# A change to a kernel

A Trainium2 kernel in Tile. Each change is traced through the code before it is run; then its result is given, and at the end why.

## The inputs

From the reference program:

~~~python
D_MODEL = 2048
BATCH = 1
SEQ = 256
DEPTH = 2
DEC_BATCH = 8
DEC_SEQ = 8
PAST_LEN = 2048
PAGE_SIZE = 128
A_HEADS = 8
A_HEAD_DIM = D_MODEL // 16
A_WIDTH = A_HEADS * A_HEAD_DIM
MOBA_BLOCK = 256
MOBA_TOPK = 3
MOBA_Q_CHUNK = 32
REL_BUCKETS = 32
REL_MAX_DIST = 128
B_HEADS = 4
B_HEAD_DIM = D_MODEL // 8
B_WIDTH = B_HEADS * B_HEAD_DIM
MLSTM_CHUNK = 64
C_WIDTH = D_MODEL
CONV_K = 3
N_EVEN = (DEPTH + 1) // 2
N_ODD = DEPTH // 2
EVEN_SPLITS = (A_WIDTH,) * 4 + (B_WIDTH,) * 5 + (B_HEADS, B_HEADS)
EVEN_IN = sum(EVEN_SPLITS)
EVEN_MIX = A_WIDTH + B_WIDTH
ODD_IN = 4 * C_WIDTH
ALPHA = (2.0 * DEPTH) ** 0.25
BETA = (8.0 * DEPTH) ** -0.25
LN_EPS = 1e-5
kernel_name = 'moba_mlstm_shortconv_deepnorm_step'
~~~

The reference program's inputs, by name, type and shape:

~~~text
x_prompt: float32 [1, 256, 2048]
x_sample: float32 [8, 8, 2048]
cache_k: float32 [1, 160, 128, 8, 128]
cache_v: float32 [1, 160, 128, 8, 128]
page_table: int32 [8, 16]
state_C: float32 [1, 8, 4, 256, 256]
state_n: float32 [1, 8, 4, 256]
state_m: float32 [1, 8, 4]
state_conv: float32 [1, 8, 2, 2048]
w_in_even: float32 [1, 2048, 9224]
w_out_even: float32 [1, 2048, 2048]
mlstm_gate_bias: float32 [1, 8]
mlstm_norm_g: float32 [1, 1024]
rel_bias: float32 [8, 32]
w_in_odd: float32 [1, 2048, 8192]
w_out_odd: float32 [1, 2048, 2048]
conv_w: float32 [1, 3, 2048]
ln_g: float32 [2, 2048]
ln_b: float32 [2, 2048]
~~~

## The kernel

This version passes the check below. Parts that the changes do not touch are left out, as marked.

~~~python
import math
from contextlib import ExitStack
import concourse.bass as bass
import concourse.tile as tile
from concourse import mybir
from concourse._compat import with_exitstack
F32 = mybir.dt.float32
F32R = mybir.dt.float32r
I32 = mybir.dt.int32
AF = mybir.ActivationFunctionType
OP = mybir.AluOpType
AX = mybir.AxisListType
PSUM = bass.MemoryType.PSUM
DRAM = bass.MemoryType.DRAM
D = 2048
T = 256
NB = 8
NS = 8
N = T + NB * NS
KT = D // 128
AH = 8
BH = 4
DK = 256
# ... lines 24 to 31 left out
C_ID, C_CM, C_SM, C_LT, C_OB, C_END = 0, 128, 256, 320, 384, 392
S_LG, S_LB, S_NG, S_CW, S_GB, S_M0, S_REL, S_HIST, S_END = 0, 32, 64, 72, 120, 122, 130, 138, 394
HOLD = "hold"
# ... lines 35 to 43 stand in the diff
def _free(ap, off, dims):
    return bass.AP(tensor=ap.tensor, offset=ap.offset + off, ap=[list(ap.ap[0])] + [list(d) for d in dims])
# ... lines 46 to 55 stand in the diff
            self.spend(engine, fixed + rate * n)
            return fn(out, *a, **k)
        return call
class Metered:
    def __init__(self, plan, engine, obj, fixed, rate):
        self.__dict__.update(plan=plan, engine=engine, obj=obj, cost=(fixed, rate))
    def __getattr__(self, name):
        return self.plan.metered(self.engine, getattr(self.obj, name), *self.cost)
class Chain:
    def __init__(self, plan):
        self.plan = plan
        self.queue = []
        self.urgent = []
        self.done = set()
        self.names = set()
        self.held = False
        self.t = 0.0
    def add(self, name, gen):
        self.names.add(name)
        self.queue.append((name, gen, self.plan.t))
    def add_urgent(self, name, gen):
        self.urgent.append((name, gen, self.plan.t))
    def step(self, paced=False):
        while self.queue or self.urgent:
            if self.urgent and not self.held:
                self.queue[0:0] = self.urgent
                self.urgent = []
            name, gen, t = self.queue[0]
            t = max(t, self.t)
            if paced and (t > self.plan.pe + SLACK or self.plan.dve > self.plan.pe + LATE):
                return False
            self.plan.t = t
            try:
                self.held = next(gen) is HOLD
                self.t = self.plan.t
                return True
            except StopIteration:
                self.t = self.plan.t
                self.held = False
                self.done.add(name)
                self.queue.pop(0)
        return False
    def until(self, name):
        while name not in self.done:
            assert self.queue or self.urgent, name
            self.step()
    def flush(self):
        while self.step():
            pass
@with_exitstack
def trunk_kernel(ctx, tc, x_in, kc, vc, pages, cst_in, seg_in, hot_in, small_in, c0_in, n0_in, w_in,
# ... lines 107 to 121 stand in the diff
    px = ctx.enter_context(tc.tile_pool(name="px", bufs=1))
    st = ctx.enter_context(tc.tile_pool(name="st", bufs=1))
    ps = ctx.enter_context(tc.tile_pool(name="ps", bufs=1, space=PSUM))
# ... lines 125 to 132 stand in the diff
    cst = pc.tile([128, C_END], F32, name="cst")
    small = pc.tile([128, S_END], F32, name="small")
    pt = pc.tile([1, NB * NPG], I32, name="pt")
    eps = pc.tile([128, 1], F32, name="eps")
    ones = pc.tile([128, 128], F32, name="ones")
# ... lines 138 to 141 left out
    onb = cst[:, C_OB:C_OB + 8]
    Xh = px.tile([128, KT, N], F32R, name="Xh")
    Xl = px.tile([128, KT, N], F32R, name="Xl")
    M = px.tile([128, KT, N], F32, name="M")
    def split(h, l, src):
        act(h, src, AF.Copy)
# ... lines 148 to 157 stand in the diff
        def __init__(self, load, pe, post=None, before=None, pre=None, split=split):
            self.load, self.pe, self.post = load, pe, post
            self.before, self.pre = before, pre
            self.group = 1
            self.split = split
    def lin_load(ct, half):
        def f(raw):
            nc.sync.dma_start(raw, w_in[ct, half])
        return f
    in_banks = []
    def lin_pe(lt, half):
# ... lines 169 to 179 stand in the diff
                c = slice(k * 128, k * 128 + 128)
                xh, xl = lt.x(kt)
# ... lines 182 to 203 stand in the diff
                            c = slice(k * 128, k * 128 + 128)
                            o = lt.ps[:, :N]
                            xh, xl = lt.x(kt)
# ... lines 207 to 217 stand in the diff
    warm = b_bank()
    for _ in range(13):
        mm(warm[:, :128], lhsT=ones, rhs=ones, start=True, stop=True)
    def x_load(a, b):
        nc.sync.dma_start(M[:, a:b, :], x_in[:, a:b, :])
    pa = tc.tile_pool(name="pa", bufs=1)
    pa_ = pa.__enter__()
# ... lines 225 to 234 stand in the diff
    qT = M[:, 8:16, 0:T]
    kT = p1_.tile([128, AH, N], F32, name="kT")
    vp = p1_.tile([128, 2, AH, 128], F32, name="vp")
    early = pa_.tile([128, 2048 + 128], F32, name="S", tag="S", bufs=2)
    hot = early[:32, 0:1024]
    rel = dr.tile([8, 512], F32, name="rel")
    def bias_rows():
        r = b_bank()
        mm(r[:8, :512], lhsT=small[:32, S_REL:S_REL + 8], rhs=hot[:, :512], start=True, stop=True)
        yield HOLD
        row = early[:8, 1024:1536]
        dve.tensor_tensor(row, r[:8, :512], hot[:8, 512:1024], op=OP.add)
        nc.gpsimd.dma_start(rel, row)
        for hf in range(2):
            for j in range(4):
                nc.gpsimd.dma_start(dt15[32 * j:32 * j + 32, hf, :],
                                    bass.AP(tensor=rel.tensor, offset=rel.offset + 512 * (4 * hf + j) + 120,
                                            ap=[[0, 4], [1, 8], [1, 136]]))
        dve.tensor_tensor(om[:, 4:8], onb[:, 0:4], onb[:, 4:8], op=OP.add)
        dve.tensor_scalar(om[:, 4:8], om[:, 4:8], 1.0, -NEG, op0=OP.subtract, op1=OP.mult)
        yield
    def post_q(h):
        def f(p):
            act(qT[:, h, :], p[:, :T], AF.Copy)
            dve.tensor_copy(qs[:, h, :], p[:, T:])
        return f
    k_seen = [0]
    def post_k(h):
        def f(p):
            act(kT[:, h, :], p, AF.Copy)
            dve.tensor_copy(ks[:, h, :], p[:, T:])
            nc.gpsimd.dma_start(k_out[h], kT[:, h, :])
            k_seen[0] += 1
        return f
    def post_v(h):
        def f(p):
            if h >= 2:
                B.until(f"v{h - 2}")
# ... lines 273 to 279 stand in the diff
        t = b_bank()
        transpose(t[:, 0:128], v[:, 0:128], ident)
        transpose(t[:, 128:256], v[:, 128:256], ident)
        transpose(t[:64, 256:384], v[:, 256:320], ident)
        yield HOLD
        c = slice(h * 128, h * 128 + 128)
        act(vp[:, :, h, :], t[:, :256].rearrange("p (j d) -> p j d", j=2), AF.Copy)
        dve.tensor_copy(vs[:, c], t[:64, 256:384])
        yield
    def sigmoid(p, out, last=None):
        act(out, p, AF.Abs)
        act(out, out, AF.Exp, scale=-1.0)
        act(out, out, AF.Ln, bias=1.0)
# ... lines 293 to 297 left out
    def gate_tile():
        return podd["p"].tile([128, N], F32, name="sg", tag="sg", bufs=2) if podd else pa_.tile([128, N], F32, name="sg", tag="sg")
    def post_ga(h):
        def g(p):
# ... lines 302 to 317 stand in the diff
        dve.tensor_reduce(st4[:, 0:1], S[:, 0:128], axis=AX.X, op=OP.max, negate=True)
        dve.tensor_reduce(st4[:, 1:2], S[:, 128:384], axis=AX.X, op=OP.max, negate=True)
        yield
        act(S[:, 0:128], S[:, 0:128], AF.Exp, bias=st4[:, 0:1], accum_out=st4[:, 2:3])
        act(S[:, 128:384], S[:, 128:384], AF.Exp, bias=st4[:, 1:2], accum_out=st4[:, 3:4])
        yield
        dve.reciprocal(st4[:, 4:6], st4[:, 2:4])
# ... lines 325 to 346 stand in the diff
    def page(b, j):
        return nc.sync.value_load(pt[0:1, b * NPG + j:b * NPG + j + 1], min_val=0, max_val=NPOOL - 1)
    def k_load(u, blk, b4):
# ... lines 350 to 355 left out
    def v_load(u, b4, pp):
        def f(raw):
            r = raw.rearrange("p (g f) -> p g f", g=2)
            for j in range(2):
                n = page(4 * u.quad + b4, 2 * pp + j)
# ... lines 361 to 379 stand in the diff
        d = dt15[:, u.half, :]
        bias = bass.AP(tensor=d.tensor, offset=d.offset + 7, ap=[list(d.ap[0]), [0, 8], [-1, 8]])
        dve.scalar_tensor_tensor(w, o[:, :64].rearrange("p (b k) -> p b k", b=8), SCALE, bias, op0=OP.mult, op1=OP.add)
        m = om[:, 4 - 4 * u.quad:12 - 4 * u.quad]
        dve.tensor_tensor(w, w, m[:, :, None].to_broadcast([128, 8, 8]), op=OP.add)
        yield
    def k_item(u, blk, b4):
        def pe(raw, between):
            if b4 == 0:
                u.kps[blk] = kv_bank()
# ... lines 390 to 397 stand in the diff
            if blk == 7:
# ... lines 399 to 408 stand in the diff
        S, G = u.S, u.G
        d = dt15[:, u.half, :]
        dve.tensor_tensor(S[:, 1920:2048], S[:, 1920:2048], _rev(d, 135, 128), op=OP.add)
        w = pa_.tile([128, 64], F32, name="w", tag="w")
        w2 = pa_.tile([128, 64], F32, name="w2", tag="w2")
# ... lines 414 to 455 left out
    def p_group(u, g):
# ... lines 457 to 463 left out
        PT = pa_.tile([128, 4, 128], F32, name="PT", tag="PT", bufs=3)
        act(PT, t.rearrange("p (j c) -> p j c", c=128), AF.Copy)
        u.PT[g] = PT
        A.done.add(f"pt{u.n}.{g}")
        yield
    def v_item(u, g, b4, pp):
        def pre():
            if (g, b4, pp) == (0, 0, 0):
                u.v = kv_bank()
# ... lines 473 to 488 stand in the diff
        def post():
            if u.n:
                A.until(f"out{u.n - 1}")
            O = pa_.tile([128, 4, 128], F32, name="O", tag="O")
            act(O, u.v.rearrange("p (b d) -> p b d", b=4), AF.Identity, scale=u.rinv[:, 0:1])
            A.add_urgent(f"out{u.n}", v_out_task(u, O))
        return Item(v_load(u, b4, 2 * g + pp), pe, post if (g, b4, pp) == (3, 3, 1) else None, pre=pre, split=False)
    def v_out_task(u, O):
# ... lines 497 to 512 left out
        m = M[:, 4 * u.half:4 * u.half + 4, T + 32 * u.quad:T + 32 * u.quad + 32]
        dve.tensor_tensor(m, m, own, op=OP.mult)
        yield
# ... lines 516 to 525 stand in the diff
        ml.ST = ml.p.tile([128, 448], F32, name="dt", tag="dt")[:, 0:N]
        ml.seg = ml.p.tile([128, 3, DK], F32, name="hn", tag="hn").rearrange("p j d -> p (j d)")[0:4, 0:2 * N]
        ml.n0 = ml.p.tile([128, BH, 2, NB], F32, name="n0")
        nc.gpsimd.dma_start(ml.seg, seg_in)
# ... lines 530 to 541 stand in the diff
        ml.on = ml.p.tile([128, 8], F32R, name="on")
        act(ml.on, onb, AF.Copy)
        nc.gpsimd.memset(ml.qw, 0.0)
        nc.gpsimd.memset(ml.vn[:, :, 256:257], 1.0)
        nc.gpsimd.memset(ml.vn[:, :, 257:258], 0.0)
    def post_gate(p):
        P2 = ml.p
# ... lines 549 to 556 left out
        act(t, t, AF.Exp, scale=-1.0)
        act(t, t, AF.Ln, bias=1.0)
# ... lines 559 to 584 left out
        ml.de = P2.tile([4, 16], F32, name="de", tag="de")
# ... lines 586 to 591 left out
    def row(i, n=128):
# ... lines 593 to 607 left out
    def post_qm(hd, kt):
        def f(p):
            if kt == 0:
                if hd >= 1:
                    B.until(f"read{hd - 1}")
                qm[hd] = ml.p.tile([128, 2, N], F32, name="qm", tag="qm")
            act(qm[hd][:, kt, :], p, AF.Copy)
        return f
    def post_km(hd, kt):
# ... lines 617 to 625 stand in the diff
        for j, (c, n) in enumerate(TOK):
            transpose(t[:n, j * 128:j * 128 + 128], km[hd][:, kt, c:c + n], ident)
        yield HOLD
        c = slice(kt * 128, kt * 128 + 128)
        w = lambda j: ml.AT[:TOK[j][1], j, 4 + hd:5 + hd]
        act(ml.ks[:64, c], t[:64, 256:384], AF.Identity, scale=w(2))
        for j in range(2):
            act(ml.kw[:, j, c], t[:, j * 128:j * 128 + 128], AF.Identity, scale=w(j))
# ... lines 634 to 671 stand in the diff
        mm(t[:, N:N + 64], lhsT=row(hd), rhs=ml.wint, start=True, stop=True)
        for kt in range(2):
            mm(t[:, N + 64 + 8 * kt:N + 72 + 8 * kt], lhsT=ml.ks[:, kt * 128:kt * 128 + 128], rhs=ml.on,
               start=True, stop=True)
        yield HOLD
# ... lines 677 to 685 left out
        for kt in range(2):
# ... lines 687 to 690 left out
        for kt in range(2):
# ... lines 692 to 700 left out
        for kt in range(2):
            mm(t[:, 0:256], lhsT=k[:, kt, 0:128], rhs=q[:, kt, 0:256], start=kt == 0, stop=kt == 1)
        for kt in range(2):
            mm(t[:, 256:384], lhsT=k[:, kt, 128:256], rhs=q[:, kt, 128:256], start=kt == 0, stop=kt == 1)
        for kt in range(2):
            mm(t[:64, 384:448], lhsT=k[:, kt, 256:320], rhs=q[:, kt, 256:320], start=kt == 0, stop=kt == 1)
        B.done.add(f"read{hd}")
        yield HOLD
# ... lines 709 to 723 stand in the diff
            elif j == 1:
# ... lines 725 to 755 stand in the diff
            dve.reciprocal(sm[:n, 4 + j:5 + j], sm[:n, j:j + 1])
            dve.tensor_scalar(hn[:n, j, :], t[:n, 0:256], sm[:n, 4 + j:5 + j], None, op0=OP.mult)
# ... lines 758 to 762 left out
        act(rs, var, AF.Ln, bias=eps)
        act(rs, rs, AF.Exp, scale=-0.5)
# ... lines 765 to 786 left out
        for kt in range(2):
# ... lines 788 to 821 left out
    def ln_tile(layer, pool, load, residual):
        def shifted(ft):
            x = residual(ft)
            dve.scalar_tensor_tensor(x, x, ALPHA, ln.c, op0=OP.mult, op1=OP.subtract)
# ... lines 826 to 832 stand in the diff
                    dve.scalar_tensor_tensor(r, x, ALPHA, p, op0=OP.mult, op1=OP.add)
                    t = a_bank()
                    mm(t[:, :N], lhsT=ones, rhs=r, start=True, stop=True)
                    act(ln.c, t[:, :N], AF.Copy, scale=float(KT))
                    dve.tensor_tensor(r, r, ln.c, op=OP.subtract)
                    dve.tensor_copy(ln.s[:, 0, :], r)
                    act(ln.s[:, 1, :], r, AF.Square)
                    shifted(1)
                else:
                    dve.tensor_tensor(r, x, p, op=OP.add)
                    ln.q = pool.tile([128, N], F32, name="lnq", tag="lnq", bufs=2)
                    act(ln.q, r, AF.Square)
                    if ft < KT - 1:
                        dve.tensor_tensor(ln.s[:, 0, :], ln.s[:, 0, :], r, op=OP.add)
                        dve.tensor_tensor(ln.s[:, 1, :], ln.s[:, 1, :], ln.q, op=OP.add)
                h, l = X2["h"][:, ft, :N], X2["l"][:, ft, :N]
                if layer == 0:
                    g = small[:, S_LG + ft:S_LG + ft + 1]
                    act(h, r, AF.Identity, scale=g)
# ... lines 852 to 857 stand in the diff
        return make
    def ln_finish(pool):
        ta, tb = a_bank(), b_bank()
        for t, a, b in ((ta, ln.s[:, 0, :], M[:, KT - 1, :]), (tb, ln.s[:, 1, :], ln.q)):
            mm(t[:, :N], lhsT=ones, rhs=a, start=True, stop=False)
# ... lines 863 to 868 left out
        act(y, var, AF.Ln, bias=eps)
        act(y, y, AF.Exp, scale=-0.5)
# ... lines 871 to 883 left out
    def mark_before(its, fn):
        its[0].before = fn
        return its
    def split_x(first, last):
        for n in range(first, last):
            kt = OUT_ORDER[n]
            split(Xh[:, n, :], Xl[:, n, :], M[:, kt, :])
    ct = 0
    def take(n):
        nonlocal ct
        r = list(range(ct, ct + n))
# ... lines 895 to 901 stand in the diff
             ("w", 1, 1), ("w", 2, 1)]
    begun = []
    def first_load(raw):
        begun.append(raw)
# ... lines 906 to 921 left out
    def load_8(raw, load=lin_load(cq[0], 1)):
        x_load(8, 12)
        load(raw)
    def load_12(raw, load=lin_load(cq[2], 1)):
        load(raw)
        x_load(12, 16)
        for t, src in ((small, small_in), (pt, pages), (hot, hot_in), (cst, cst_in)):
            nc.sync.dma_start(t, src)
    items += group_items(first[:3], 4)
    for it in items[:3]:
# ... lines 932 to 950 stand in the diff
            if step[0] == "h":
# ... lines 952 to 1001 stand in the diff
        for u in X2["U"]:
# ... lines 1003 to 1012 stand in the diff
    class Late:
        def tile(self, *a, **k):
            return podd["p"].tile(*a, **k)
    late = Late()
# ... lines 1017 to 1036 stand in the diff
        B.until("stats")
        t = late.tile([128, N], F32, name="z", tag="z", bufs=3)
        e = late.tile([128, 2], F32, name="ze", tag="ze", bufs=3)
        act(e, p[:, N:N + 2], AF.Copy)
        dve.scalar_tensor_tensor(t, ln.mean, e[:, 0:1], p[:, :N], op0=OP.mult, op1=OP.subtract)
# ... lines 1042 to 1085 left out
    def post_b(ft):
        def f(p):
            sg = odd.pop(("m", ft))
            t, a = normed(p)
            dve.scalar_tensor_tensor(sg, t, a, sg, op0=OP.subtract, op1=OP.mult)
            split(Xh[:, ft, :], Xl[:, ft, :], sg)
            ln_norm(ft, ln.mean, ln.y)
            ln_affine(0, ft, M[:, ft, :])
        return f
# ... lines 1095 to 1108 stand in the diff
            its[0].before = lambda: nc.scalar.preload_act_table_set("natural_log_exp_and_others")
        items += its
    assert ct == N_TILES
# ... lines 1112 to 1116 left out
    def ahead(limit):
        nonlocal n_load, n_split, splits
        while True:
            moved = False
            if n_load < len(items) and (n_load < RAW or n_load - RAW in freed):
                raws[n_load] = st.tile([128, 1024], F32, name="raw", tag="raw", bufs=RAW)
# ... lines 1123 to 1127 left out
            elif n_split < n_load and n_split < limit:
# ... lines 1129 to 1133 left out
                elif splits < used_up + HL:
# ... lines 1135 to 1138 left out
                    ready[n_split] = freed[n_split] = plan.t
                    hls[n_split] = (h, l)
                    n_split += 1
                    splits += 1
                    moved = True
# ... lines 1144 to 1152 stand in the diff
        for f, t in pending:
            plan.t = t
            f = f()
            if callable(f):
                again.append((f, plan.t))
        pending = again
    ahead(HL)
    i = 0
    while i < len(items):
        it = items[i]
# ... lines 1163 to 1173 left out
        plan.t = max(ready[i + n] for n in range(g))
# ... lines 1175 to 1178 left out
        end = plan.pe
# ... lines 1180 to 1193 left out
    finish = ln_finish(late)
    next(finish)
    total, sh, sl = (late.tile([128, N], t, name=n, tag=n) for n, t in (("lst", F32), ("lsh", F32R), ("lsl", F32R)))
    dve.tensor_tensor(total, ln.s[:, 0, :], M[:, KT - 1, :], op=OP.add)
    split(sh, sl, total)
# ... lines 1199 to 1205 stand in the diff
        mm(t, lhsT=X2["eye"], rhs=X2["l"][:, ft, :N], start=False, stop=False)
        mm(t, lhsT=X2["minus"], rhs=sh, start=False, stop=False)
        mm(t, lhsT=X2["minus"], rhs=sl, start=False, stop=True)
# ... lines 1209 to 1253 left out
def kernel(x_prompt, x_sample, cache_k, cache_v, page_table, state_C, state_n, state_m, state_conv,
# ... lines 1255 to 1286 left out
    for step in MLSTM_ORDER:
# ... lines 1288 to 1313 left out
    cs = r["cs_o"].reshape(BH, NB, 128, 2, DK).transpose(1, 0, 3, 2, 4).reshape(1, NB, BH, DK, DK)
    ns = r["n_o"].transpose(3, 1, 2, 0).reshape(1, NB, BH, DK)
    m = r["m_o"]
    cv = r["conv_o"].reshape(128, 16, 9, 2).transpose(2, 3, 1, 0).reshape(9, 2, D)
# ... lines 1318 to 1323 left out
~~~

## The check

Each version is built for the chip and then run in the instruction-level simulator with its race detector on. The run must end, and the outputs must be finite and agree with the reference within bounds. A version can fail by a data race, a semaphore race, a deadlock, NaN or inf, wrong values, a read of memory that it has not written, or a refusal by the build. The simulator fills memory that was never written with NaN and refuses most reads of bytes that still belong to an earlier tile. Tile gives a tile its slot at its first write; tiles of one tag take their slots in the order in which the code first writes them, while other ready work may be reordered; a deadlock over slots is found when the kernel is built.

## Change 1, to the kernel above

~~~diff
--- before.py
+++ after.py
@@ -35,9 +35,7 @@
 OUT_ORDER = [8, 9, 10, 11, 12, 13, 0, 1, 2, 3, 4, 5, 6, 7, 14, 15]
 MLSTM_ORDER = ("h0", "h1", "g0", "h2", "g1", "h3", "g2", "g3")
 TAIL = 4
-HEAD = 49, 78
-BETWEEN = 4
-SLACK = 0.1
+SLACK = -0.3
 LATE = 3.5
 def _rev(ap, first, n):
     return bass.AP(tensor=ap.tensor, offset=ap.offset + first, ap=[list(ap.ap[0]), [-1, n]])
@@ -46,10 +44,10 @@
 class Plan:
     def __init__(self):
         self.pe = self.act = self.dve = self.dma = self.t = 0.0
-    def spend(self, engine, cost):
-        self.t = max(getattr(self, engine), self.t) + cost
-        setattr(self, engine, self.t)
-        self.t += 0.1
+    def spend(self, engine, cost, after=0.12):
+        end = max(getattr(self, engine), self.t) + cost
+        setattr(self, engine, end)
+        self.t = end + after
     def metered(self, engine, fn, fixed, rate):
         def call(out, *a, **k):
             n = max(math.prod(x.shape[1:]) for x in (out,) + a[:1] if hasattr(x, "shape"))
@@ -107,15 +105,17 @@
                  y_out, k_out, v_out, cp_out, cs_out, n_out, m_out, conv_out):
     nc = tc.nc
     plan = Plan()
-    act = plan.metered("act", nc.scalar.activation, 0.07, 0.00086)
-    dve = Metered(plan, "dve", nc.vector, 0.06, 0.00105)
-    def mm(out, lhsT, rhs, passes=4, **k):
-        plan.spend("pe", math.prod(rhs.shape[1:]) * (passes if rhs.dtype == F32 else 1) / 2400)
-        plan.t -= 0.1
+    act = plan.metered("act", nc.scalar.activation, 0.17, 0.00087)
+    dve = Metered(plan, "dve", nc.vector, 0.155, 0.00104)
+    def mm(out, lhsT, rhs, tiles=1, **k):
+        n = math.prod(rhs.shape[1:])
+        cost = max(n * 1.68e-3, 0.21) if rhs.dtype == F32 else max(n * 0.46e-3, 0.11)
+        plan.t -= 0.2
+        plan.spend("pe", cost / tiles, 0.2)
         nc.tensor.matmul(out, lhsT=lhsT, rhs=rhs, **k)
     def transpose(out, in_, identity):
-        plan.spend("pe", 0.11)
-        plan.t -= 0.1
+        plan.t -= 0.2
+        plan.spend("pe", 0.22, 0.2)
         nc.tensor.transpose(out, in_, identity)
     ctx.enter_context(tc.manual_schedule())
     pc = ctx.enter_context(tc.tile_pool(name="pc", bufs=1))
@@ -125,8 +125,8 @@
     dr = ctx.enter_context(tc.tile_pool(name="dr", bufs=1, space=DRAM))
     def bank(tag, bufs, shape=(128, 512)):
         return ps.tile(list(shape), F32, name=tag, tag=tag, bufs=bufs)
-    lin_bank = lambda: bank("lin", 2)
-    kv_bank = lambda: bank("kv", 3)
+    lin_bank = lambda: bank("lin", 3)
+    kv_bank = lambda: bank("kv", 2)
     a_bank = lambda: bank("mA", 1)
     b_bank = lambda: bank("mB", 1)
     c_bank = lambda: bank("mC", 1)
@@ -148,10 +148,9 @@
         dve.tensor_tensor(l, src, h.bitcast(F32), op=OP.subtract)
     items = []
     podd = {}
-    LIN = "lin"
     class Lin:
-        def __init__(self, ct, post, tag=LIN, x=None, n=N):
-            self.ct, self.post, self.tag, self.x, self.n, self.ps = ct, post, tag, x or even_x, n, None
+        def __init__(self, ct, post, x=None, n=N):
+            self.ct, self.post, self.x, self.n, self.ps = ct, post, x or even_x, n, None
     def even_x(kt):
         return Xh[:, kt, :], Xl[:, kt, :]
     class Item:
@@ -169,11 +168,10 @@
         def f(hl, between):
             h, l = hl
             if half == 0:
-                if lt.tag == LIN:
-                    if len(in_banks) > 1 and f"post{in_banks[-2]}" in C.names:
-                        C.until(f"post{in_banks[-2]}")
-                    in_banks.append(lt.ct)
-                lt.ps = lin_bank() if lt.tag == LIN else kv_bank()
+                if len(in_banks) > 2 and f"post{in_banks[-3]}" in C.names:
+                    C.until(f"post{in_banks[-3]}")
+                in_banks.append(lt.ct)
+                lt.ps = lin_bank()
             o = lt.ps[:, :lt.n]
             for k in range(8):
                 kt = half * 8 + k
@@ -182,22 +180,24 @@
                 mm(o, lhsT=h[:, c], rhs=xh, start=kt == 0, stop=False)
                 mm(o, lhsT=h[:, c], rhs=xl, start=False, stop=False)
                 mm(o, lhsT=l[:, c], rhs=xh, start=False, stop=kt == KT - 1)
-                if k == 3:
+                if k % 2:
                     between()
         return f
     def lin_items(lt):
         return [Item(lin_load(lt.ct, half), lin_pe(lt, half), (lambda lt=lt: lt.post(lt.ps[:, :lt.n])) if half else None)
                 for half in range(2)]
-    def group_items(lts, step):
+    def group_items(lts, step, need=None):
         out = []
         for half in range(2):
             its = [Item(lin_load(lt.ct, half), None, (lambda lt=lt: lt.post(lt.ps[:, :N])) if half else None)
                    for lt in lts]
             def pe(hls, between, half=half):
                 if half == 0:
-                    for lt in lts:
-                        lt.ps = lin_bank() if lt.tag == LIN else kv_bank()
+                    for n, lt in enumerate(lts):
+                        lt.ps = lin_bank() if n < 2 else kv_bank()
                 for k0 in range(0, 8, step):
+                    if need:
+                        need(half * 8 + k0)
                     for lt, (h, l) in zip(lts, hls):
                         for k in range(k0, k0 + step):
                             kt = half * 8 + k
@@ -207,11 +207,13 @@
                             mm(o, lhsT=h[:, c], rhs=xh, start=kt == 0, stop=False)
                             mm(o, lhsT=h[:, c], rhs=xl, start=False, stop=False)
                             mm(o, lhsT=l[:, c], rhs=xh, start=False, stop=kt == KT - 1)
+                            if need and k % 2:
+                                between()
             its[0].group = len(lts)
             its[0].pe = pe
             out += its
         return out
-    A, B, C = Chain(plan), Chain(plan), Chain(plan)
+    A, B, C, E = (Chain(plan) for _ in range(4))
     nc.scalar.preload_act_table_set("natural_log_exp_and_others")
     dve.memset(ones, 1.0 / D)
     dve.memset(eps, EPS)
@@ -225,10 +227,11 @@
     qs = pa_.tile([128, AH, 64], F32, name="qs")
     ks = pa_.tile([128, AH, 64], F32, name="ks")
     vs = pa_.tile([64, AH * 128], F32, name="vs")
-    qp = pa_.tile([128, AH, 4, 32], F32, name="qp")
+    qp = [pa_.tile([128, 4, 4, 32], F32, name=f"qp{i}") for i in range(2)]
     dt15 = pa_.tile([128, 2, 136], F32, name="dt15")
     om = pa_.tile([128, 12], F32, name="om")
-    nc.gpsimd.memset(qp, 0.0)
+    for t in qp:
+        nc.gpsimd.memset(t, 0.0)
     nc.gpsimd.memset(om, NEG)
     p1 = tc.tile_pool(name="p1", bufs=1)
     p1_ = p1.__enter__()
@@ -273,7 +276,8 @@
             v = p1_.tile([128, N], F32, name="vstage", tag="vstage", bufs=2)
             act(v, p, AF.Copy)
             nc.gpsimd.dma_start(v_out[h], v)
-            B.add(f"v{h}", v_natural(h, v))
+            B.add_urgent(f"v{h}", v_natural(h, v))
+            (B, E)[h % 2].add(f"attn{h}", prompt_head(h, (b_bank, c_bank)[h % 2]))
         return f
     def v_natural(h, v):
         yield
@@ -302,16 +306,15 @@
             sg = gate_tile()
             yield from sigmoid(p, sg)
             dve.tensor_tensor(M[:, h, :], p, sg, op=OP.mult)
-            B.add(f"attn{h}", prompt_head(h))
         return lambda p: C.add(f"post{cga[h]}", g(p))
-    def prompt_head(h):
+    def prompt_head(h, x_bank):
         bt = p1_.tile([128, 256], F32, name="bt", tag="bt", bufs=2)
         nc.gpsimd.dma_start(bt, bass.AP(tensor=rel.tensor, offset=rel.offset + 512 * h, ap=[[1, 128], [1, 256]]))
-        s = b_bank()
+        s = x_bank()
         mm(s[:, 0:128], lhsT=qT[:, h, 0:128], rhs=kT[:, h, 0:128], start=True, stop=True)
         mm(s[:, 128:384], lhsT=qT[:, h, 128:256], rhs=kT[:, h, 0:256], start=True, stop=True)
         yield HOLD
-        S = p1_.tile([128, 384], F32, name="pS", tag="pS")
+        S = p1_.tile([128, 384], F32, name="pS", tag="pS", bufs=2)
         st4 = p1_.tile([128, 8], F32, name="st4", tag="st4", bufs=2)
         dve.scalar_tensor_tensor(S[:, 0:128], s[:, 0:128], SCALE, _rev(bt, 127, 128), op0=OP.mult, op1=OP.add)
         dve.scalar_tensor_tensor(S[:, 128:384], s[:, 128:384], SCALE, _rev(bt, 255, 256), op0=OP.mult, op1=OP.add)
@@ -325,22 +328,25 @@
         dve.tensor_scalar(S[:, 0:128], S[:, 0:128], st4[:, 4:5], None, op0=OP.mult)
         dve.tensor_scalar(S[:, 128:384], S[:, 128:384], st4[:, 5:6], None, op0=OP.mult)
         yield
-        t = b_bank()
+        t = x_bank()
         for j in range(3):
             transpose(t[:, j * 128:j * 128 + 128], S[:, j * 128:j * 128 + 128], ident)
         yield HOLD
-        P = p1_.tile([128, 384], F32, name="pP", tag="pP")
+        P = p1_.tile([128, 384], F32, name="pP", tag="pP", bufs=2)
         act(P, t[:, :384], AF.Copy)
         yield
-        o = b_bank()
+        B.until(f"v{h}")
+        o = x_bank()
         mm(o[:, 0:256], lhsT=vp[:, 0, h, :], rhs=P[:, 0:256], start=True, stop=False, skip_group_check=True)
         mm(o[:, 128:256], lhsT=vp[:, 1, h, :], rhs=P[:, 256:384], start=False, stop=True, skip_group_check=True)
         yield HOLD
+        while f"post{cga[h]}" not in C.done:
+            yield HOLD
         dve.tensor_tensor(M[:, h, 0:T], o[:, 0:256], M[:, h, 0:T], op=OP.mult)
         yield
     class Unit:
         def __init__(self, n):
-            self.n, self.quad, self.half = n, n // 2, n % 2
+            self.n, self.quad, self.half = n, n % 2, n // 2
             self.kps, self.PT = {}, {}
     units = [Unit(n) for n in range(4)]
     pv_groups = [0]
@@ -361,19 +367,19 @@
                 nc.sync.dma_start(r[:, j, :], vc[bass.ds(n, 1), :, 512 * u.half:512 * u.half + 512]
                                   .rearrange("o p f -> (o p) f"))
         return f
-    def k_start(quad):
+    def k_start(u):
         for b in range(4):
             c = 8 * b
-            src = qs[:, :, 32 * quad + c:32 * quad + c + 8]
+            src = qs[:, 4 * u.half:4 * u.half + 4, 32 * u.quad + c:32 * u.quad + c + 8]
             if b % 2:
-                act(qp[:, :, b, c:c + 8], src, AF.Copy)
+                act(qp[u.n % 2][:, :, b, c:c + 8], src, AF.Copy)
             else:
-                dve.tensor_copy(qp[:, :, b, c:c + 8], src)
+                dve.tensor_copy(qp[u.n % 2][:, :, b, c:c + 8], src)
     def k_own(u):
         o = a_bank()
         for j in range(4):
             h = 4 * u.half + j
-            mm(o[32 * j:32 * j + 32, :64], lhsT=qs[:, h, 32 * u.quad:32 * u.quad + 32], rhs=ks[:, h, :], passes=2,
+            mm(o[32 * j:32 * j + 32, :64], lhsT=qs[:, h, 32 * u.quad:32 * u.quad + 32], rhs=ks[:, h, :], tiles=4,
                start=True, stop=True)
         yield HOLD
         w = u.S[:, 2048:2112].rearrange("p (b k) -> p b k", b=8)
@@ -390,8 +396,8 @@
             o = u.kps[blk]
             v = raw.rearrange("p (g h k) -> p g h k", g=2, h=4)
             for j in range(4):
-                mm(o[32 * j:32 * j + 32, :256], lhsT=qp[:, 4 * u.half + j, b4, :], rhs=v[:, :, j, :],
-                   passes=2, start=b4 == 0, stop=b4 == 3)
+                mm(o[32 * j:32 * j + 32, :256], lhsT=qp[u.n % 2][:, j, b4, :], rhs=v[:, :, j, :],
+                   tiles=4, start=b4 == 0, stop=b4 == 3)
         def post():
             act(u.S[:, blk * 256:blk * 256 + 256], u.kps.pop(blk)[:, :256], AF.Identity, scale=SCALE,
                 accum_out=u.G[:, blk:blk + 1])
@@ -399,10 +405,11 @@
                 A.add(f"softmax{u.n}", softmax(u))
         def pre():
             if (blk, b4) == (0, 0):
+                k_start(u)
                 u.S = pa_.tile([128, 2048 + 128], F32, name="S", tag="S", bufs=2)
                 u.G = pa_.tile([128, 8], F32, name="G", tag="G", bufs=2)
-            if (u.n, blk, b4) == (0, 7, 0) or u.n and (blk, b4) == (0, 0):
-                assert k_seen[0] == AH
+            if (blk, b4) == (7, 0):
+                assert k_seen[0] >= 4 * u.half + 4
                 A.add_urgent(f"own{u.n}", k_own(u))
         return Item(k_load(u, blk, b4), pe, post if b4 == 3 else None, pre=pre, split=False)
     def softmax(u):
@@ -473,16 +480,15 @@
             if (b4, pp) == (0, 0):
                 A.until(f"pt{u.n}.{g}")
             if (g, b4, pp) == (3, 3, 1):
-                if u.n == 0:
-                    C.until(f"post{cga[-1]}")
-                    B.until("v7")
+                C.until(f"post{cga[4 * u.half + 3]}")
+                B.until(f"v{4 * u.half + 3}")
                 A.until(f"po{u.n}")
         def pe(raw, between):
             r = raw.rearrange("p (g f) -> p g f", g=2)
             for n in range(2):
                 for j in range(4):
                     mm(u.v[32 * j:32 * j + 32, 128 * b4:128 * b4 + 128],
-                       lhsT=u.PT[g][:, 2 * pp + n, 32 * j:32 * j + 32], rhs=r[:, n, 128 * j:128 * j + 128], passes=2,
+                       lhsT=u.PT[g][:, 2 * pp + n, 32 * j:32 * j + 32], rhs=r[:, n, 128 * j:128 * j + 128], tiles=4,
                        start=g == b4 == pp == n == 0, stop=g == 3 and pp == n == 1, skip_group_check=True)
             if b4 == 3 and pp == 1:
                 pv_groups[0] += 1
@@ -516,10 +522,15 @@
     class ML:
         pass
     ml = ML()
+    ml.cb, ml.c_next = [], 0
+    ml.dec = pc.tile([128, 32], F32, name="dec")
+    kd, vd = (dr.tile([BH, 4, 64, DK], F32R, name=n) for n in ("kd", "vd"))
     written = {}
     qm, km = {}, {}
     def open_mlstm():
+        C.until(f"post{cga[-1]}")
         B.flush()
+        E.flush()
         p1.__exit__(None, None, None)
         ml.pool = tc.tile_pool(name="p2", bufs=1)
         ml.p = ml.pool.__enter__()
@@ -530,12 +541,11 @@
         nc.gpsimd.dma_start(ml.n0, n0_in)
         nc.gpsimd.memset(ml.ST, 0.0)
         ml.AT = ml.p.tile([128, 3, 12], F32, name="AT")
-        ml.dec = ml.p.tile([128, 32], F32, name="dec")
         ml.negM = ml.p.tile([4, N], F32, name="negM")
         ml.wint = ml.p.tile([4, 64], F32, name="wint")
         ml.kw = ml.p.tile([128, 2, DK], F32, name="kw")
         ml.ks = ml.p.tile([128, DK], F32R, name="kws")
-        ml.vs = ml.p.tile([128, 2, DK], F32R, name="vms")
+        ml.vs = ml.p.tile([64, 2, DK], F32R, name="vms")
         ml.vn = ml.p.tile([128, 3, 258], F32, name="vn")
         ml.qw = ml.p.tile([128, 2, 8, 64], F32, name="qw")
         ml.qn = ml.p.tile([128, 2, 64], F32, name="qn")
@@ -617,9 +627,19 @@
         def f(p):
             if kt == 0:
                 km[hd] = ml.p.tile([128, 2, N], F32, name="km", tag="km")
+                if hd == 0:
+                    c_load(4)
             act(km[hd][:, kt, :], p, AF.Copy, scale=1.0 / 16)
             B.add(f"k{hd}.{kt}", k_natural(hd, kt))
         return f
+    C_ORDER = [4 * i + p for p in range(4) for i in range(2)]
+    def c_load(count):
+        for _ in range(count):
+            if ml.c_next < BH * NB:
+                c = ml.p.tile([128, 512], F32, name="cb", tag="cb", bufs=4)
+                nc.gpsimd.dma_start(c, c0_in[ml.c_next // NB, C_ORDER[ml.c_next % NB]])
+                ml.cb.append(c)
+                ml.c_next += 1
     def k_natural(hd, kt):
         yield
         t = b_bank()
@@ -634,38 +654,37 @@
         yield HOLD
         dve.scalar_tensor_tensor(ml.ks[64:128, c], t[:64, 256:384], w(2), ml.ks[:64, c].bitcast(F32),
                                  op0=OP.mult, op1=OP.subtract)
+        if kt == 1:
+            for r in range(4):
+                nc.gpsimd.dma_start(kd[hd, r], ml.ks[64 * (r // 2):64 * (r // 2) + 64, :])
         yield
     def post_vm(hd, kt):
         def f(p):
             v = M[:, 8 + 2 * hd + kt, :]
             act(v, p, AF.Copy)
-            B.add(f"v{hd}.{kt}", vm_natural(v, kt))
+            B.add(f"v{hd}.{kt}", vm_natural(hd, v, kt))
             if kt == 1:
                 B.add(f"mlstm{hd}", mlstm_head(hd))
         return f
-    def vm_natural(v, kt):
+    def vm_natural(hd, v, kt):
         yield
         t = b_bank()
         for j, (c, n) in enumerate(TOK):
             transpose(t[:n, j * 128:j * 128 + 128], v[:, c:c + n], ident)
         yield HOLD
         c = slice(kt * 128, kt * 128 + 128)
-        act(ml.vs[:64, 0, c], t[:64, 256:384], AF.Copy)
-        act(ml.vs[64:128, 0, c], t[:64, 256:384], AF.Copy)
+        act(ml.vs[:, 0, c], t[:64, 256:384], AF.Copy)
         act(ml.vn[:, 0:2, c], t[:, 0:256].rearrange("p (j c) -> p j c", j=2), AF.Copy)
         yield HOLD
         act(ml.vn[:64, 2, c], t[:64, 256:384], AF.Copy)
-        for o in (0, 64):
-            dve.tensor_tensor(ml.vs[o:o + 64, 1, c], t[:64, 256:384], ml.vs[:64, 0, c].bitcast(F32), op=OP.subtract)
+        dve.tensor_tensor(ml.vs[:, 1, c], t[:64, 256:384], ml.vs[:, 0, c].bitcast(F32), op=OP.subtract)
+        if kt == 1:
+            for r in range(4):
+                nc.gpsimd.dma_start(vd[hd, r], ml.vs[:, r % 2, :])
         yield
     def mlstm_head(hd):
         P2, AT, vn, kw, qw = ml.p, ml.AT, ml.vn, ml.kw, ml.qw
         q, k = qm[hd], km[hd]
-        def c_load(b):
-            c = P2.tile([128, 512], F32, name="cb", tag="cb", bufs=3)
-            nc.gpsimd.dma_start(c, c0_in[hd, b])
-            return c
-        cb = [c_load(b) for b in range(3)]
         col = lambda j, base, n=128: AT[:n, j, base + hd:base + hd + 1]
         t = b_bank()
         mm(t[:, 0:N], lhsT=row(hd), rhs=ml.negM, start=True, stop=True)
@@ -709,15 +728,21 @@
         dve.tensor_tensor(dt[:, 0:384], t[:, 0:384], dt[:, 0:384], op=OP.mult)
         dve.tensor_tensor(dt[:64, 384:448], t[:64, 384:448], dt[:64, 384:448], op=OP.mult)
         yield
-        def k_part(b):
-            kb = P2.tile([128, DK], F32R, name="kb", tag="kb", bufs=2)
-            act(kb, ml.ks.bitcast(F32), AF.Identity, scale=onb[:, b:b + 1])
-            return kb
         hn = P2.tile([128, 3, DK], F32, name="hn", tag="hn")
         sm = P2.tile([128, 64], F32, name="sm", tag="sm")
         dve.memset(sm[:, 32:48], 1.0)
+        s_ = c_bank()
+        def states(p):
+            cb = [ml.cb.pop(0) for _ in range(2)]
+            for kt in range(2):
+                for i, b in enumerate(C_ORDER[2 * p:2 * p + 2]):
+                    mm(s_[32 * i:32 * i + 32, :256], lhsT=qw[:, kt, b, 32 * i:32 * i + 32],
+                       rhs=cb[i][:, kt * 256:kt * 256 + 256], tiles=2, start=p == kt == 0, stop=False,
+                       skip_group_check=True)
+            c_load(2)
         for j, (c, n) in enumerate(TOK):
-            t = c_bank() if j == 2 else b_bank()
+            states(j)
+            t = s_ if j == 2 else b_bank()
             o = t[:n, :257]
             if j == 0:
                 mm(o, lhsT=dt[:, 0:128], rhs=vn[:, 0, :257], start=True, stop=True)
@@ -725,31 +750,12 @@
                 mm(o, lhsT=dt[:, 128:256], rhs=vn[:, 0, :257], start=True, stop=False)
                 mm(o, lhsT=dt[:, 256:384], rhs=vn[:, 1, :257], start=False, stop=True)
             else:
-                mm(o, lhsT=dt[:64, 384:448], rhs=vn[:64, 2, :257], start=True, stop=False, skip_group_check=True)
+                yield
+                states(3)
                 for kt in range(2):
                     mm(t[:64, 256:257], lhsT=ml.qn[:, kt, :], rhs=vn[:, 0, 256:257], start=False, stop=False,
                        skip_group_check=True)
-                kb = k_part(0)
-                yield
-                for b in range(NB):
-                    for kt in range(2):
-                        mm(t[:64, :256], lhsT=qw[:, kt, b, :], rhs=cb[b][:, kt * 256:kt * 256 + 256], start=False,
-                           stop=b == 7 and kt == 1, skip_group_check=True)
-                    u = b_bank()
-                    for kt in range(2):
-                        for n_ in range(2):
-                            mm(u[:, kt * 256:kt * 256 + 256], lhsT=kb[:, kt * 128:kt * 128 + 128],
-                               rhs=ml.vs[:, n_, :], start=n_ == 0, stop=n_ == 1)
-                    if b < NB - 1:
-                        kb = k_part(b + 1)
-                    yield HOLD
-                    dve.scalar_tensor_tensor(cb[b], cb[b], ml.dec[:, 8 * hd + b:8 * hd + b + 1], u,
-                                             op0=OP.mult, op1=OP.add)
-                    nc.gpsimd.dma_start(cs_out[hd, b], cb[b])
-                    if b < NB - 1:
-                        yield
-                    if b + 3 < NB:
-                        cb.append(c_load(b + 3))
+                mm(o, lhsT=dt[:64, 384:448], rhs=vn[:64, 2, :257], start=False, stop=True, skip_group_check=True)
             yield HOLD
             dve.tensor_scalar(sm[:n, j:j + 1], t[:n, 256:257], -1.0, col(j, 8, n), op0=OP.mult, op1=OP.max)
             dve.tensor_tensor(sm[:n, j:j + 1], t[:n, 256:257], sm[:n, j:j + 1], op=OP.max)
@@ -826,7 +832,6 @@
         def make(ft):
             def f(p):
                 x, r = residual(ft), M[:, ft, :]
-                load(ft + 4)
                 if ft == 0:
                     ln.s = pool.tile([128, 2, N], F32, name="lns", tag="lns")
                     ln.c = pool.tile([128, N], F32, name="lnc", tag="lnc")
@@ -852,6 +857,7 @@
                     dve.scalar_tensor_tensor(l, r, g, h.bitcast(F32), op0=OP.mult, op1=OP.subtract)
                 elif ft < KT - 1:
                     split(h, l, r)
+                load(ft + 3)
                 if ft < KT - 2:
                     shifted(ft + 2)
             return f
@@ -895,7 +901,7 @@
         ct += n
         return r
     cq, ck, cv, cga = take(8), take(8), take(8), take(8)
-    first = [Lin(c, post_q(h), "kv" if h == 2 else LIN) for h, c in enumerate(cq)]
+    first = [Lin(c, post_q(h)) for h, c in enumerate(cq)]
     def x_split(a, b):
         split(Xh[:, a:b, :], Xl[:, a:b, :], M[:, a:b, :])
     START = [("x", 0, 2), ("w", 0, 0), ("x", 2, 4), ("w", 1, 0), ("w", 2, 0), ("x", 4, 6), ("x", 6, 8), ("w", 0, 1),
@@ -932,19 +938,27 @@
         it.load, it.split = first_load, first_split
     items[3].load, items[3].split = load_8, lambda *t: (x_split(8, 12), split(*t))
     items[5].load, items[5].split = load_12, lambda *t: (split(*t), x_split(12, 16))
-    for lt in first[3:]:
+    for lt in first[3:4]:
         items += lin_items(lt)
     lh = []
-    for h, c in enumerate(ck):
-        lh += lin_items(Lin(c, post_k(h)))
-    for h in range(AH):
-        lh += lin_items(Lin(cv[h], post_v(h)))
-        lh += lin_items(Lin(cga[h], post_ga(h)))
+    def k_tile(h):
+        return lin_items(Lin(ck[h], post_k(h)))
+    def v_tiles(h):
+        return lin_items(Lin(cv[h], post_v(h))) + lin_items(Lin(cga[h], post_ga(h)))
+    for h in range(4):
+        lh += k_tile(h)
+    for lt in first[4:]:
+        lh += lin_items(lt)
+    for h in range(4):
+        lh += v_tiles(h)
+    for h in range(4, AH):
+        lh += k_tile(h) + v_tiles(h)
     def first_gate(p):
         open_mlstm()
         C.add(f"post{g_ct}", post_gate(p))
     g_ct = take(1)[0]
     lh += lin_items(Lin(g_ct, first_gate))
+    late_gates = []
     for step in MLSTM_ORDER:
         for n, c in enumerate(take(6 if step[0] == "h" else 4)):
             i = int(step[1])
@@ -952,50 +966,49 @@
                 lh += lin_items(Lin(c, (post_qm, post_km, post_vm)[n // 2](i, n % 2)))
             else:
                 lh += lin_items(Lin(c, (post_om, post_gm)[n % 2](2 * i + n // 2, c)))
+                if i < BH - 1:
+                    late_gates.append(c)
     assert ct == EVEN_TILES
     segs = {}
     for u in units:
         segs["K", u.n] = [k_item(u, blk, b4) for blk in range(8) for b4 in range(4)]
         segs["V", u.n] = [v_item(u, g, b4, pp) for g in range(4) for b4 in range(4) for pp in range(2)]
     order = [it for s in ("K0", "K1", "V0", "K2", "V1", "K3", "V2", "V3") for it in segs[s[0], int(s[1])]]
-    lh[1].pre = lambda: (posts(), k_start(0), B.add("bias", bias_rows()))
+    lh[1].pre = lambda: (posts(), B.add("bias", bias_rows()))
     items += lh[:2]
     used = 2
     free = len(lh) - TAIL
-    head, n_head = HEAD
     for n, it in enumerate(order):
-        if n == 32:
-            items += lh[used:used + BETWEEN]
-            used += BETWEEN
-        if n in (80, 144, 208, 240) and items[-1].post is order[n - 1].post and used < len(lh):
-            items.append(lh[used])
-            used += 1
-        if n == 92:
-            old = it.pre
-            it.pre = lambda old=old: (old(), k_start(1))
         items.append(it)
-        done = n + 1
-        goal = head * done // n_head if done < n_head else head + (free - head) * (done - n_head) // (len(order) - n_head)
-        items += lh[used:max(goal, used)]
-        used = max(goal, used)
+        goal = 2 + (free - 2) * (n + 1) // len(order)
+        items += lh[used:goal]
+        used = goal
     items += lh[used:]
     def last_half():
-        A.until("out3")
-        B.flush()
-        C.flush()
+        A.until("out1")
+        for c in late_gates:
+            C.until(f"post{c}")
         split_x(0, 8)
     items[-1].pre = last_half
+    def need_even(n):
+        if n == 0:
+            split_x(8, 10)
+        elif n == 4:
+            A.until("out3")
+            split_x(10, 14)
+        elif n == 14:
+            B.flush()
+            C.flush()
+            split_x(14, 16)
+            to_out_even()
     def to_out_even():
-        for n in (8, 10, 12):
-            split_x(n, n + 2)
-            C.step()
-        C.flush()
-        split_x(14, 16)
         ml.pool.__exit__(None, None, None)
         pa.__exit__(None, None, None)
         g = tc.tile_pool(name="po", bufs=1)
         podd["g"] = g
         p = podd["p"] = g.__enter__()
+        for ft in range(3):
+            residual_load(ft)
         X2["h"] = p.tile([128, KT, N + 2], F32R, name="X2h")
         X2["l"] = p.tile([128, KT, N + 2], F32R, name="X2l")
         X2["U"] = [p.tile([128, 338], F32, name=f"U{i}") for i in range(2)]
@@ -1003,10 +1016,9 @@
             nc.gpsimd.memset(u[:, 0:2], 0.0)
         X2["nc"] = p.tile([128, 16, 18], F32, name="ncv")
         X2["eye"], X2["minus"] = (p.tile([128, 128], F32R, name=n) for n in ("eye", "minus"))
+    def odd_operands():
         act(X2["eye"], ident, AF.Copy)
         act(X2["minus"], ones, AF.Copy, scale=-1.0)
-        for ft in range(4):
-            residual_load(ft)
         for i, o in enumerate((S_LG, S_LB)):
             split(X2["h"][:, :, N + i], X2["l"][:, :, N + i], small[:, o:o + KT])
     X2 = {}
@@ -1017,20 +1029,58 @@
     xr = {}
     def residual_load(ft):
         if ft < KT:
-            xr[ft] = late.tile([128, N], F32, name="xr", tag="xr", bufs=5)
+            xr[ft] = late.tile([128, 512], F32, name="xr", tag="xr", bufs=3)[:, 0:N]
             nc.gpsimd.dma_start(xr[ft], x_in[:, ft, :])
     make = ln_tile(0, late, residual_load, lambda ft: xr[ft])
-    lts = [Lin(c, make(ft), "kv") for ft, c in enumerate(take(16))]
-    its = []
-    for lt in lts:
-        its += lin_items(lt)
-    items += mark_before(its, to_out_even)
+    lts = [Lin(c, make(ft)) for ft, c in enumerate(take(16))]
+    items += group_items(lts[:3], 2, need_even)
+    for n, lt in enumerate(lts[3:]):
+        its = lin_items(lt)
+        if n == 2:
+            its[0].before = odd_operands
+        items += its
+    def new_states():
+        kvS = Xl[:, 8:16, :].rearrange("p a n -> p (a n)")[:, 0:2048].rearrange("p (t j g d) -> p t j g d", t=2, j=2, g=2)
+        def keys(hd):
+            kS, vS = (kvS[:, t, hd % 2] for t in range(2))
+            for i in range(4):
+                for g in range(2):
+                    row = 8 * (4 * g + i)
+                    for t, src in ((kS, kd), (vS, vd)):
+                        nc.gpsimd.dma_start(t[32 * i:32 * i + 32, g, :], src[hd, :, row:row + 8, :])
+            return kS, vS
+        def state(n):
+            c = late.tile([128, 512], F32, name="xr", tag="xr", bufs=3)
+            nc.gpsimd.dma_start(c, c0_in[n // NB, n % NB])
+            return c
+        kv = {0: keys(0)}
+        cs = [state(n) for n in range(2)]
+        for n in range(BH * NB):
+            hd, b = divmod(n, NB)
+            if b == 0 and hd + 1 < BH:
+                kv[hd + 1] = keys(hd + 1)
+            for _ in range(6):
+                yield
+            kS, vS = kv[hd]
+            r = slice(32 * (b % 4), 32 * (b % 4) + 32)
+            u = c_bank()
+            for kt in range(2):
+                mm(u[:, kt * 256:kt * 256 + 256], lhsT=kS[r, b // 4, kt * 128:kt * 128 + 128], rhs=vS[r, b // 4, :],
+                   start=True, stop=True)
+            yield HOLD
+            c = cs.pop(0)
+            dve.scalar_tensor_tensor(c, c, ml.dec[:, n:n + 1], u, op0=OP.mult, op1=OP.add)
+            nc.gpsimd.dma_start(cs_out[hd, b], c)
+            if n + 2 < BH * NB:
+                cs.append(state(n + 2))
+            yield
     def ln_even():
         yield from ln_finish(late)
         nc.scalar.preload_act_table_set("silu_and_others")
         B.done.add("stats")
     def to_odd():
         B.add("ln", ln_even())
+        E.add("states", new_states())
     def odd_x(kt):
         return X2["h"][:, kt, :], X2["l"][:, kt, :]
     def normed(p):
@@ -1095,14 +1145,15 @@
     lts = []
     for ft in range(KT):
         for kind in (post_c, post_xin, post_g, post_b):
-            lts.append(Lin(take(1)[0], kind(ft), "kv", x=odd_x, n=N + 2))
+            lts.append(Lin(take(1)[0], kind(ft), x=odd_x, n=N + 2))
     its = []
     for lt in lts:
         its += lin_items(lt)
+    its[64].before = E.flush
     items += mark_before(its, to_odd)
     make = ln_tile(1, late, lambda ft: None, lambda ft: M[:, ft, :])
     for ft, c in enumerate(take(16)):
-        its = lin_items(Lin(c, make(ft), "kv"))
+        its = lin_items(Lin(c, make(ft)))
         if ft == 0:
             its[0].before = B.flush
         if ft == KT - 1:
@@ -1144,9 +1195,8 @@
             if not moved:
                 return
     def stages():
-        C.step(True)
-        B.step(True)
-        A.step(True)
+        for chain in (C, B, E, A):
+            chain.step(True)
     def posts():
         nonlocal pending
         again = []
@@ -1199,7 +1249,7 @@
     for _ in finish:
         pass
     split(X2["h"][:, KT - 1, :N], X2["l"][:, KT - 1, :N], M[:, KT - 1, :])
-    banks = [kv_bank, kv_bank, kv_bank, lin_bank, lin_bank, c_bank, a_bank, b_bank]
+    banks = [kv_bank, kv_bank, lin_bank, lin_bank, lin_bank, c_bank, a_bank, b_bank]
     for ft in range(KT):
         t = banks[ft % 8]()[:, :N]
         mm(t, lhsT=X2["eye"], rhs=X2["h"][:, ft, :N], start=True, stop=False)
~~~

### Trace

1. The hunks in order.
- Constants, `Plan.spend`, `mm`, `transpose`: Python cost model only; they move emission order.
- PSUM: `lin` 2→3 slots, `kv` 3→2; `Lin` loses its tag; `lin_pe` waits on `in_banks[-3]`; `between()` on odd k.
- `group_items`: `need` hook; tiles n<2 in `lin`, n=2 in `kv`. New chain E.
- `qp` becomes two tiles; `post_v` starts `prompt_head` on B (`mB`) or E (`mC`); `pS`, `pP` get 2 slots; HOLD spin on the gate post.
- Units: quad = n%2, half = n//2; `k_start(u)` per unit; new waits in `v_item`.
- mLSTM: `ml.dec` moves to `pc`; DRAM `kd`, `vd`; `ml.vs` 64 partitions; `cb` 4 slots; `states(p)` into `s_`; state update removed.
- `load(ft + 3)`, `xr` [128, 512] with 3 slots; item order; `last_half`, `need_even`, `odd_operands`.
- `new_states` in `Xl[:, 8:16]`, `xr`, `mC`; `E.flush`; final bank list.

2. PSUM count: 3 + 2 + `mA` + `mB` + `mC` = 8 banks. The final list names `kv` twice and `lin` three times, equal to the slots. A group takes 2 `lin` and 1 `kv`, and the next `lin_pe` takes the third `lin`.

3. Does a `lin` slot get rewritten before its deferred reader is emitted? Tile c can need the slot of the `lin` tile three back. `C.until(f"post{in_banks[-3]}")` forces that reader where it sits on C. The `pending` handling lies in left-out lines.

4. `qp`: unit n uses `qp[n%2]`, so quad fixes the buffer. `k_start` writes columns c..c+8 of slice b, the same places for units 0 and 2; the rest stays at the memset zero. Unit 0 needs `qs` heads 0..3, all in `items` before `lh`, with `posts()` in `lh[1].pre`. `lh` has 8+8+16+24+2+48+32 = 138 items, free = 134, `order` = 256. At n=28, 2 + 132·28//256 = 16 items are placed, so keys 0..3 (items 0..7) precede the assert `k_seen[0] >= 4`. Unit 1 asserts the same 4. Unit 2 starts at n=96 with 51 items placed; `qs` 4..7 are items 8..15. Its assert at n=124 sees 65 ≥ 56 items.

5. Does the spin `while f"post{cga[h]}" not in C.done: yield HOLD` loop for ever inside an `until`? It does if B is driven by `until` with the post missing. `post_v(h)` calls `B.until(f"v{h-2}")`; `v{h-2}` is urgent and goes to the front once B is not held. B held in a spin of even head h' needs `post{cga[h']}`; `stages` steps C first, but paced. A spin during `B.until` cannot advance C. `v_item.pre` and `open_mlstm` put `C.until` first. For `post_v(h)`, `v{h-2}` was added two value tiles earlier and `post_ga(h-2)` lies between. This depends on pacing and remains a small risk of a build-time loop.

6. `prompt_head` on E reads `rel` by DMA; `bias_rows` on B writes it. `bias` is added at `lh[1]`, head 1 at item 21 or later, with B stepped in between. `qT = M[:, 8:16]` is overwritten by `post_vm` only after `open_mlstm` runs `E.flush()`. `B.until(f"v{h}")` precedes the read of `vp`.

7. `states`: C_ORDER = [0,4,1,5,2,6,3,7]. `c_load(4)` loads batches 0,4,1,5; each `states` pops two, then loads two; `ml.c_next` stops at 32. Slot reuse waits only on matmuls already emitted. Batch b owns sample tokens 8b..8b+8, so b=p sits in columns 0..31 of `qw` and b=4+p in 32..63, matching `32*i`. p=kt=0 sets start for quadrant 0 (i=0) and quadrant 1 (i=1). The Trainium skill (PSUM — Partial Sum Buffer) states that a starting matmul clears the bits of the whole bank on the quadrants it writes, and a later one overwrites where the bit is clear. Column 256 is therefore overwritten by the first `ml.qn` matmul and accumulated by the next two. Columns 0..255 accumulate throughout. All partitions 0..63 of `[:64, :257]` are written before the read.

8. `kd`/`vd`: r=0,1 take the high part `ml.ks[0:64]`, r=2,3 the low part; `vd[r]` is hi, lo, hi, lo. The 32 rows per batch give all four products. Both sides are F32R; the Trainium skill (DMA: Bandwidth & Descriptors) says a float32r destination casts and needs the GpSimd queue, which these DMAs use. `kt == 1` follows kt=0 on B, so all 256 columns are written. `ml.vs` ops read one PSUM input and one SBUF input at partition 0.

9. `last_half` splits OUT_ORDER[0:8] = M 8..13, 0, 1 into `Xh[:, 0:8]` while the last item (half 1) reads `Xh[:, 8:16]`. M 0,1 need `out0`, `out1` (half 0) and their heads; M 8..13 need `late_gates` (i<3) and mLSTM heads 0..2. `need_even(0)` splits M 2,3; (4) waits `out3` and splits M 4..7, read from kt=10; (14) flushes and splits M 14,15 before kt=14 is multiplied. With step 2 the calls fall on 0,2,…,14, so each branch runs once.

10. `xr` with 3 slots: 0..2 are loaded in `to_out_even`. Post ft=0 reads `xr[0]`, shifts `xr[1]`, loads 3 (slot of 0, readers emitted), shifts `xr[2]`. Post ft=1 reads `xr[1]`, loads 4, shifts `xr[3]`, loaded at ft=0. ft=12 loads 15; ft=13 shifts 15. `odd_operands` writes columns N, N+1 before the odd layer reads them.

11. `new_states` addressing: 8·320 = 2560 ≥ 2048 elements. Destination [32, 256], source [4, 8, 256], equal counts; row = 8b for b = 4g+i. `Xl[:, 8:16]` is free after the even output tiles. `post_b(ft=8)` is tile 35 (items 70, 71), after `its[64].before = E.flush`. `keys(hd+1)` is emitted after head hd−1's matmuls. `state` holds at most three live `xr` tiles: n, n+1, then n+2 after n's store is emitted.

12. `new_states` matmuls: `lhsT` and `rhs` start at partition 0, 32, 64, 96 for b%4 = 0..3, K=32, output on partition 0. The Trainium skill (TensorE: Matmul & The Clock Gate) allows row positions 0/32/64/96. Do two row tiles write one bank unordered? Both writes into one `u` share row r. The next `u` uses another row tile in the same `mC` slot, but its first write waits for the release of the old `u`, which depends on the DVE read that waited for those matmuls. F32R operands written by DMA at row 96 meet builder checks that no printed line shows. SBUF: `p1` grows 3072 B, `p2` by one 2048 B slot, `qp` is unchanged, `xr` goes 6400→6144 B; the totals lie in left-out lines.

13. Weighing. No printed line gives a certain fault. The riskiest new access is the reuse of bank `mC` by changing row tiles, closed by the DVE read `dve.scalar_tensor_tensor(c, c, ml.dec[...], u, ...)` between them. Residual risks: the HOLD spin or a slot deadlock at build, SBUF growth or an F32R refusal, a race from reordering. The forecast is a pass.

Verdict before the run: it passes the check (chance of passing: 57 in 100).

### Result

The version passed the check.

## Why change 1 passed

A near version deadlocked:

~~~text
DeadlockException: Deadlock detected!
Tile raw_8701 (needed by I-8711, InstDMACopy from kernel.py::360) is waiting for a slot of tag 'raw' (without tag= or offset=, a tile's tag is its name) of pool 'st' (bufs=9); all of that tag's slots are held by raw_8297, raw_8324, raw_8380, raw_8405, raw_8460, raw_8487, raw_8614, raw_8646, raw_8667.
Tile cb_7814 (needed by I-7815, InstDMACopy from kernel.py::637) is waiting for a slot of tag 'cb' (without tag= or offset=, a tile's tag is its name) of pool 'p2' (bufs=4); all of that tag's slots are held by cb_7401, cb_7403, cb_7405, cb_7407.
[cut]
~~~

From that version to this one (the hunks that bear on the fault; 8 others are left out):

~~~diff
--- before.py
+++ after.py
@@ -523,7 +523,7 @@
         pass
     ml = ML()
-    ml.cb = {}
+    ml.cb, ml.c_next = [], 0
     ml.dec = pc.tile([128, 32], F32, name="dec")
-    kd, vd = dr.tile([BH, 128, DK], F32R, name="kd"), dr.tile([BH, 64, 2, DK], F32R, name="vd")
+    kd, vd = (dr.tile([BH, 4, 64, DK], F32R, name=n) for n in ("kd", "vd"))
     written = {}
     qm, km = {}, {}
@@ -628,13 +628,17 @@
             if kt == 0:
                 km[hd] = ml.p.tile([128, 2, N], F32, name="km", tag="km")
-                ml.cb[hd] = [c_load(hd, b) for b in C_ORDER[:4]]
+                if hd == 0:
+                    c_load(4)
             act(km[hd][:, kt, :], p, AF.Copy, scale=1.0 / 16)
             B.add(f"k{hd}.{kt}", k_natural(hd, kt))
         return f
     C_ORDER = [4 * i + p for p in range(4) for i in range(2)]
-    def c_load(hd, b):
-        c = ml.p.tile([128, 512], F32, name="cb", tag="cb", bufs=4)
-        nc.gpsimd.dma_start(c, c0_in[hd, b])
-        return c
+    def c_load(count):
+        for _ in range(count):
+            if ml.c_next < BH * NB:
+                c = ml.p.tile([128, 512], F32, name="cb", tag="cb", bufs=4)
+                nc.gpsimd.dma_start(c, c0_in[ml.c_next // NB, C_ORDER[ml.c_next % NB]])
+                ml.cb.append(c)
+                ml.c_next += 1
     def k_natural(hd, kt):
         yield
@@ -726,14 +732,13 @@
         sm = P2.tile([128, 64], F32, name="sm", tag="sm")
         dve.memset(sm[:, 32:48], 1.0)
-        cb = ml.cb.pop(hd)
         s_ = c_bank()
         def states(p):
+            cb = [ml.cb.pop(0) for _ in range(2)]
             for kt in range(2):
                 for i, b in enumerate(C_ORDER[2 * p:2 * p + 2]):
                     mm(s_[32 * i:32 * i + 32, :256], lhsT=qw[:, kt, b, 32 * i:32 * i + 32],
-                       rhs=cb[2 * p + i][:, kt * 256:kt * 256 + 256], tiles=2, start=p == kt == 0, stop=False,
+                       rhs=cb[i][:, kt * 256:kt * 256 + 256], tiles=2, start=p == kt == 0, stop=False,
                        skip_group_check=True)
-            if p < 2:
-                cb.extend(c_load(hd, b) for b in C_ORDER[2 * p + 4:2 * p + 6])
+            c_load(2)
         for j, (c, n) in enumerate(TOK):
             states(j)
~~~

The weak place is tag `cb`: 4 slots for 32 state tiles, read by `states` matmuls on the deferred chain B. The deciding rule comes from the check's statement: tiles of one tag are first written in the order the code writes them. A load emitted early therefore takes a slot ahead of one needed sooner.

The near version ran `ml.cb[hd] = [c_load(hd, b) for b in C_ORDER[:4]]` in `post_km` for every head. `B.until(f"read{hd - 1}")` forces the previous head only up to `B.done.add(f"read{hd}")`, which precedes its `states` calls. Head hd's four loads can thus be written before head hd−1's `cb.extend(...)`.

The message fits: cb_7401, cb_7403, cb_7405 and cb_7407 hold every slot and cb_7814 waits. It names no head. Likely the four are head hd's batch and cb_7814 is head hd−1's fifth tile. `states(2)` needs that tile, and the holders' readers come after it on B. The wait of raw_8701 is likely a consequence of the stalled matmuls.

Here `if hd == 0: c_load(4)` primes once, and `ml.c_next` makes one queue in order of use. Each `states` pops two tiles, emits their matmuls, then calls `c_load(2)`, so a load waits only on readers already emitted. That these lines alone remove the deadlock is not run.

The trace in hindsight. Step 7 decided it: "Slot reuse waits only on matmuls already emitted" is the property the near version lacked, though step 13 ranked `mC` as riskiest.

Step 12 is false in "`p2` by one 2048 B slot": the printed lines also drop `kb` (2 × 1024 B) and move `ml.dec` (128 B) out, a net change of −128 B.

Step 3 is too broad in "The `pending` handling lies in left-out lines": the loop of `posts()` over `pending` is printed, and the lines that first fill it are left out. Step 3 rested on those lines, step 5 on pacing, step 12 on unseen builder checks and space totals. The pass settles that the HOLD spin ends, the space fits and the F32R operands build. Row tiles alternating in `mC` on a chip: not run.

To carry over. When a prefetch into a tag with few slots moves out of the chain that consumes it, list the loads in written order against their readers. Check that no later consumer's loads fill all slots before an earlier consumer's remaining loads are written.
